# A change to a kernel

A Trainium2 kernel in raw Bass. Each change is traced through the code before it is run; then its result is given, and at the end why.

## The inputs

From the reference program:

~~~python
D_MODEL = 1024
BATCH = 1
SEQ = 128
DEPTH = 1
DEC_BATCH = 1
DEC_SEQ = 1024
PAST_LEN = 128
GRID_W = 64
HEAD_DIM = 64
ATTN_WIDTH = D_MODEL // 2
N_HEADS = ATTN_WIDTH // HEAD_DIM
N_KV_HEADS = max(N_HEADS // 4, 1)
Q_PER_KV = N_HEADS // N_KV_HEADS
KV_WIDTH = N_KV_HEADS * HEAD_DIM
CONV_WIDTH = D_MODEL - ATTN_WIDTH
CONV_K = 3
WINDOW = 128
BLOCK = 128
ROPE_BASE = 10000.0
AXIS_DIM = HEAD_DIM // 2
N_FREQ = AXIS_DIM // 2
N_GROUPS = 4
EXPERTS_PER_GROUP = 8
N_EXPERTS = N_GROUPS * EXPERTS_PER_GROUP
TOP_K = 2
D_EXPERT = D_MODEL // 4
IN_WIDTH = ATTN_WIDTH + 2 * KV_WIDTH + 3 * CONV_WIDTH
EPS = 1e-6
NEG = -1e30
SCALE = HEAD_DIM ** -0.5
kernel_name = "hybrid_swa_shortconv_hmoe_diffusion_step"
_drawn_inputs = setup_inputs
def setup_inputs(seed: int = 0) -> dict:
    key = jax.random.key(seed)
    ks = jax.random.split(key, 32)
    f32 = jnp.float32
    def nrm(k, shape, scale):
        return jax.random.normal(k, shape, f32) * scale
    L, D = DEPTH, D_MODEL
    return {
        "x_prompt": nrm(ks[0], (BATCH, SEQ, D), 1.0),
        "x_sample": nrm(ks[1], (DEC_BATCH, DEC_SEQ, D), 1.0),
        "cache_k": nrm(ks[2], (DEC_BATCH, DEPTH, PAST_LEN, N_KV_HEADS, HEAD_DIM), 1.0),
        "cache_v": nrm(ks[3], (DEC_BATCH, DEPTH, PAST_LEN, N_KV_HEADS, HEAD_DIM), 1.0),
        "c": nrm(ks[4], (DEC_BATCH, D), 1.0),
        "c_ctx": nrm(ks[5], (D,), 1.0),
        "w_mod": nrm(ks[6], (L, D, 6 * D), 0.5 * D ** -0.5),
        "b_mod": nrm(ks[7], (L, 6 * D), 0.02),
        "norm1_g": 1.0 + nrm(ks[8], (L, D), 0.02),
        "w_in": nrm(ks[9], (L, D, IN_WIDTH), D ** -0.5),
        "conv_w": nrm(ks[10], (L, CONV_K, CONV_WIDTH), CONV_K ** -0.5),
        "conv_b": nrm(ks[11], (L, CONV_WIDTH), 0.02),
        "sink": nrm(ks[12], (L, N_HEADS), 0.5),
        "attn_out_g": 1.0 + nrm(ks[13], (L, ATTN_WIDTH), 0.02),
        "conv_out_g": 1.0 + nrm(ks[14], (L, CONV_WIDTH), 0.02),
        "w_o": nrm(ks[15], (L, ATTN_WIDTH + CONV_WIDTH, D), (ATTN_WIDTH + CONV_WIDTH) ** -0.5),
        "norm2_g": 1.0 + nrm(ks[16], (L, D), 0.02),
        "w_coarse": nrm(ks[17], (L, D, N_GROUPS), D ** -0.5),
        "b_coarse": nrm(ks[18], (L, N_GROUPS), 0.01),
        "w_fine": nrm(ks[19], (L, D, N_EXPERTS), D ** -0.5),
        "b_fine": nrm(ks[20], (L, N_EXPERTS), 0.01),
        "w_gate": nrm(ks[21], (L, N_EXPERTS, D, D_EXPERT), D ** -0.5),
        "w_up": nrm(ks[22], (L, N_EXPERTS, D, D_EXPERT), D ** -0.5),
        "w_down": nrm(ks[23], (L, N_EXPERTS, D_EXPERT, D), D_EXPERT ** -0.5),
        "final_g": 1.0 + nrm(ks[24], (D,), 0.02),
    }
def setup_inputs(seed=0):
    import zlib
    import numpy as np
    out = dict(_drawn_inputs(seed))
    spreads = {}
    factors = {'norm1_g': 3.063,
     'conv_b': 8.0,
     'sink': 64.0,
     'attn_out_g': 8.0,
     'conv_out_g': 5.815,
     'norm2_g': 3.738,
     'b_coarse': 6.193,
     'b_fine': 8.0,
     'final_g': 8.106,
     'cache_k': 8.0,
     'cache_v': 8.0}
    for name, (base, spread) in spreads.items():
        noise = np.random.default_rng([zlib.crc32(name.encode()), seed]).standard_normal(out[name].shape)
        drawn = base * np.exp(spread * noise) if base else spread * noise
        out[name] = __import__('jax').numpy.asarray(drawn.astype(out[name].dtype))
    for name, factor in factors.items():
        out[name] = (out[name] * factor).astype(out[name].dtype)
    return out
~~~

## The kernel

This version passes the check below. Parts that the changes do not touch are left out, as marked.

~~~python
import concourse.bass as bass
from concourse import mybir
from contextlib import ExitStack
import numpy as np
P = 128
D = 1024
KD = D // P
N_LAT, N_CTX = 1024, 128
T = N_LAT + N_CTX
NT = T // P
NB = N_LAT // P
HD = 64
KV = 2
QG = 4
H = KV * QG
CG = 4
GROUPS, PER_GROUP = 4, 8
NE = GROUPS * PER_GROUP
TOPK = 2
FE = 256
# ... lines 21 to 30 left out
def build(nc, a):
# ... lines 32 to 35 left out
    ds = bass.ds
    root = ExitStack()
    def allocator(stack, side="left"):
        def sb(name, shape, dt=F32):
            return stack.enter_context(nc.sbuf_tensor(name, shape, dt, side=side))
        return sb
    def sem(name):
        return root.enter_context(nc.semaphore(name))
    class Chain:
        def __init__(self, eng, name):
            self.eng, self.sem, self.count = eng, sem(name), 0
        def link(self, ins):
            ins.then_inc(self.sem, 1)
            self.count = self.count + 1
            self.eng.wait_ge(self.sem, self.count)
# ... lines 51 to 54 left out
    def raw(ap):
        return ap.bitcast(F32)
# ... lines 57 to 61 left out
    with root:
        sb = allocator(root)
        PS = root.enter_context(nc.psum_tensor("PS", [P, 8, 512], F32))
# ... lines 65 to 69 left out
        before = sb("before", [P, P])
# ... lines 71 to 79 left out
        stack24 = ExitStack()
        sb24 = allocator(stack24)
        cat = sb24("cat", [P, KD, T])
        HALF, FC = KD // 2 * 2 * FE, FE // P
        def expert_weights(stack, suffix=""):
            return (allocator(stack)("gu_lo" + suffix, [P, 3, 2, HALF], F32R),
# ... lines 86 to 91 stand in the diff
            w_gu = allocator(same)("w_gu", [P, 3, 2, HALF])
        with ExitStack() as same:
            sb3 = allocator(same)
            wo_hi = sb3("wo_hi", [P, KD, D], F32R)
# ... lines 96 to 108 left out
            total = sb3("total", [P, 2, H])
# ... lines 110 to 118 left out
        folded = sb12("folded", [P, 2, 32])
# ... lines 120 to 134 left out
        s_folding = sem("s_folding")
# ... lines 136 to 174 left out
        s_masked = sem("s_masked")
        s_exp = sem("s_exp")
# ... lines 177 to 183 left out
        s_wog = sem("s_wog")
        s_wohi = sem("s_wohi")
# ... lines 186 to 196 left out
        with ExitStack() as st:
# ... lines 198 to 253 left out
            NBLK = NT
            NSTEP = NBLK * QG
# ... lines 256 to 334 left out
            def att_gpsimd(pool):
                for n in range(2):
                    pool.wait_ge(s_wi[n], 16)
                    pool.tensor_scalar(w_hi[n][:], w_raw[n][:], 1.0, 1.0, ALU.mult,
                                       ALU.mult).then_inc(s_whi, 1)
# ... lines 340 to 350 left out
                for c in range(2):
                    pool.dma_start(folded[:, c, :], mod_parts[c, :].rearrange("(q n) -> q n", n=32)
# ... lines 353 to 355 left out
                pool.wait_ge(s_foldin, 48)
                gain = norm2_fold[64:96, :].unsqueeze(1).to_broadcast([32, 2, 32])
                pool.tensor_tensor(gained[64:96, :, :], folded[64:96, :, :], gain,
                                   ALU.mult).then_inc(s_folding, 1)
# ... lines 360 to 368 stand in the diff
                    pool.dma_start(mod_g2[0, c * D:(c + 1) * D].rearrange("(q n) -> q n", n=32),
                                   folded[96:P, c, :]).then_inc(s_modrows, 16)
                pool.wait_ge(s_modrows, 64)
                def gain_rows(c):
                    pool.wait_ge(s_wo[c % 2], 16 * (c // 2 + 1))
                    pool.wait_ge(s_wohi, c + 1)
                    pool.tensor_scalar(wo_raw[c % 2][:], wo_raw[c % 2][:], out_g[:, c:c + 1], 1.0,
                                       ALU.mult, ALU.mult).then_inc(s_wog, 1)
                def low_rows(c, half):
                    cols = slice(half * 512, half * 512 + 512)
                    pool.wait_ge(s_wog, c + 1)
                    pool.tensor_tensor(wo_lo[:, c, cols], wo_raw[c % 2][:, cols], raw(wo_hi[:, c, cols]),
                                       ALU.subtract).then_inc(s_wolo, 1)
# ... lines 382 to 396 left out
            def att_scalar(act):
# ... lines 398 to 401 left out
                def square(t):
# ... lines 403 to 409 left out
                    act.activation(ssq[b][:, 1:2], ssq[b][:, 0:1], ACT.Sqrt, bias=eps_col[:],
                                   scale=1.0 / D).then_inc(s_std, 1)
                def high(n):
                    act.wait_ge(s_wi[n % 2], 16 * (n // 2 + 1))
                    act.wait_ge(s_proj, n - 1)
                    act.activation(w_hi[n % 2][:], w_raw[n % 2][:], ACT.Copy).then_inc(s_whi, 1)
# ... lines 416 to 420 left out
                def h_head(k):
                    act.activation(h_hi[:, k, 0:HEAD], cat[:, k, 0:HEAD], ACT.Copy,
                                   scale=s1[:, 0, k:k + 1]).then_inc(s_hhi, 1)
                def h_tail(k):
                    for c, tok in TAILS:
                        act.activation(h_hi[:, k, tok], cat[:, k, tok], ACT.Copy,
                                       scale=s1[:, c, k:k + 1]).then_inc(s_hhb, 1)
                def shift_high(half):
                    act.wait_ge(s_mcol, half + 3)
                    act.activation(h_hi[:, 4 * half:4 * half + 4, T:T + 2],
                                   PS[:, 6 + half, 0:8].rearrange("p (k c) -> p k c", c=2),
                                   ACT.Copy).then_inc(s_shifthi, 1)
# ... lines 433 to 465 left out
                def evict(s, out):
                    b = taken_a[0] % 2
                    act.activation(bias_a[:, b, :], shift_of(s), ACT.Copy).then_inc(s_abias, 1)
# ... lines 469 to 478 left out
                for n in range(2, NCONV):
# ... lines 480 to 487 left out
                    if n % 3 == 2:
                        act.wait_ge(s_taken, 2 * g + 1)
                        act.activation(y_sb[:], u_sb[:], ACT.Identity, bias=conv_b[:, g:g + 1],
                                       scale=conv_w[:, 3 * g + 1:3 * g + 2]).then_inc(s_y0, 1)
# ... lines 492 to 528 left out
                def wo_high(c):
                    act.wait_ge(s_wo[c % 2], 16 * (c // 2 + 1))
                    act.activation(wo_hi[:, c, :], wo_raw[c % 2][:], ACT.Copy,
                                   scale=out_g[:, c:c + 1]).then_inc(s_wohi, 1)
# ... lines 533 to 548 left out
            def att_vector(dve):
# ... lines 550 to 722 left out
                def rope_half(h):
                    cols = slice(h * 512, h * 512 + 512)
# ... lines 725 to 816 left out
            def att_tensor(pe):
                def turn(t):
# ... lines 819 to 823 left out
                    cols = xn[t % 2][:].rearrange("p (q k) -> p k q", k=KD)
# ... lines 825 to 971 left out
                def score(m):
                    b, g = m // QG, m % QG
                    if m >= 2:
                        pe.wait_ge(s_masked, 2 * m - 2)
# ... lines 976 to 1082 left out
        s_zero = sem("s_zero")
# ... lines 1084 to 1086 left out
        s_wd = [sem(f"s_wd{i}") for i in range(3)]
        stack45 = ExitStack()
        sb45 = allocator(stack45, "right")
        slotf = sb45("slotf", [P, TOPK, NT])
        entry = sb45("entry", [P, TOPK, NT, 2, NE])
        tab = sb45("tab", [P, NE], I32)
# ... lines 1093 to 1098 stand in the diff
            sb4 = allocator(st, "right")
            with ExitStack() as same:
                allocator(same, "right")("below_xrows", [P, 3 * D])
                xrows = allocator(same, "right")("xrows", [P, 3, D])
            with ExitStack() as same:
                allocator(same, "right")("below_gu_hi", [P, 6 * D])
                gu_hi0 = allocator(same, "right")("gu_hi0", [P, 2, HALF], F32R)
# ... lines 1106 to 1133 left out
            tot = sb4("tot", [P, NE])
# ... lines 1135 to 1149 left out
            def mix_sync(sp):
# ... lines 1151 to 1153 left out
                def load_d(n):
                    sp.dma_start(w_d[:, n % 3, :], a["w_down"][n]).then_inc(s_wd[n % 3], 16)
# ... lines 1156 to 1195 left out
            def mix_gpsimd(pool):
                def fold_squares(t):
                    pool.wait_ge(s_csq, t + 1)
                    four = csq[:].rearrange("p (g c) n -> p g c n", g=2)
                    pool.tensor_tensor(four[:, :, 0:2, :], four[:, :, 0:2, :],
                                       four[:, :, 2:4, :], ALU.add).then_inc(s_folded, 1)
                    pool.wait_ge(s_folded, 2 * t + 1)
                    pool.tensor_tensor(four[:, :, 0, :], four[:, :, 0, :],
                                       four[:, :, 1, :], ALU.add).then_inc(s_folded, 1)
# ... lines 1205 to 1220 left out
            def mix_scalar(act):
                def prepare(t):
                    act.wait_ge(s_o, t + 1)
                    act.activation(csq[:], tile(cat, t), ACT.Square).then_inc(s_csq, 1)
                    if t > 1:
                        prepare_high(t)
                def prepare_high(t):
                    act.activation(cat_hi[t % 2][:], tile(cat, t), ACT.Copy).then_inc(s_chi, 1)
                def group_std(t):
# ... lines 1230 to 1232 left out
                    act.activation(gstd[:], PS[:, 6 if t else 7, 0:2 * P:P], ACT.Sqrt, bias=eps_col[:],
                                   scale=2.0 / D).then_inc(s_gstd, 1)
# ... lines 1235 to 1250 left out
                def root(bias, scale_of, t):
                    act.activation(xss[:, 1:2], scale_of, ACT.Sqrt, bias=bias,
                                   scale=1.0 / D).then_inc(s_xstd, 1)
                def body(t):
# ... lines 1255 to 1261 left out
                    act.activation(halves(att[:]), ATT_BANKS, ACT.Copy,
                                   scale=grs[:, 0:1]).then_inc(s_att, 1)
# ... lines 1264 to 1275 left out
                def last_att(i):
# ... lines 1277 to 1279 left out
                    act.activation(att[:, HALF_COLS[i]], PS[:, i, :], ACT.Copy,
                                   scale=grs[:, 0:1]).then_inc(s_att, 1)
# ... lines 1282 to 1314 left out
            def mix_vector(dve):
                chain.eng = dve
                link = chain.link
# ... lines 1318 to 1384 left out
                def choose(b):
# ... lines 1386 to 1391 left out
                    dve.tensor_tensor(ce[:, tiles, :], coarse, spread(cmax[:, tiles], GROUPS),
                                      ALU.subtract).then_inc(s_rdve, 1)
# ... lines 1394 to 1405 left out
                    dve.tensor_tensor(both[:, tiles, :], oh[:, 0, tiles, :], oh[:, 1, tiles, :],
                                      ALU.add).then_inc(s_both, 1)
# ... lines 1408 to 1452 left out
                def add_table(b):
# ... lines 1454 to 1457 left out
                    else:
                        dve.wait_ge(s_tabread, b)
                        dve.tensor_tensor(tabacc[:], PS[:, 7, TABLE:TABLE + 2 * NE], tabacc[:],
                                          ALU.add).then_inc(s_tabread, 1)
# ... lines 1462 to 1474 left out
                def low_weights(h):
                    dve.wait_ge(s_hi, h + 1)
                    dve.tensor_tensor(gu_lo[:, 0, h, :], w_gu[:, 0, h, :], raw(gu_hi0[:, h, :]),
                                      ALU.subtract).then_inc(s_lo, 1)
# ... lines 1479 to 1489 left out
                dve.tensor_scalar(xss[:, 4:5], xss[:, 0:1], 1.0 / D, float(EPS),
                                  ALU.mult, ALU.add).then_inc(s_bias, 1)
# ... lines 1492 to 1504 left out
                link(dve.tensor_tensor(tot[:], PS[:, 1, 0:NE], tabacc[:, 0:NE], ALU.add))
                dve.tensor_scalar(no_slot[:], tot[:], 0.0, float(BIG), ALU.is_equal, ALU.mult
                                  ).then_inc(s_empty, 1)
                dve.wait_ge(s_empty, 1)
                dve.scalar_tensor_tensor(tab[:], tot[:], -1.0, no_slot[:], ALU.add, ALU.add
# ... lines 1510 to 1512 left out
                                  ).then_inc(s_tab, 1)
                weigh(6, 3, 3)
                low_weights(0)
# ... lines 1516 to 1521 stand in the diff
                dve.wait_ge(s_gatesum, 1)
                dve.tensor_tensor(gtab[:], PS[:, 2, 0:NE], tabacc[:, NE:2 * NE], ALU.add
                                  ).then_inc(s_tab, 1)
                low_weights(1)
            def main_group(pe, t, n, g):
# ... lines 1527 to 1533 left out
                if t == 0:
                    pe.wait_ge(s_masked, 2 * NT * QG - 2 + 2 * g)
# ... lines 1536 to 1554 left out
            def mix_tensor(pe):
# ... lines 1556 to 1652 left out
                placed(PS[:, 1, 0:NE], 3, slice(0, 1), first=False).then_inc(s_tabps, 1)
                pe.wait_ge(s_gate, 4)
                placed(PS[:, 2, 0:NE], 2, slice(1, 2), final=False)
                placed(PS[:, 2, 0:NE], 3, slice(1, 2), first=False).then_inc(s_gatesum, 1)
# ... lines 1657 to 1659 left out
        s_g2row = sem("s_g2row")
# ... lines 1661 to 1665 left out
        s_xhi = sem("s_xhi")
        s_xlo = sem("s_xlo")
        s_gu = sem("s_gu")
        s_silu = sem("s_silu")
# ... lines 1670 to 1675 stand in the diff
        s_shift = sem("s_shift")
        s_odone = sem("s_odone")
        s_oid = sem("s_oid")
# ... lines 1679 to 1685 stand in the diff
        s_heldhot, heldhot_base = s_hlb, 2 * KD
        s_yhi, yhi_base = s_hhi, KD
        s_ylo, ylo_base = s_s1, 4
        s_blend = sem("s_blend")
        s_x3, x3_base = s_tap, 4 * CG
# ... lines 1691 to 1695 left out
        LAP = (NE + 2) // 3
        HELD = NE - 1
        ORDER = [4, 5, 0, 1, 8, 6, 2, 3, 7]
        DVE_SUM = ORDER[1]
# ... lines 1700 to 1705 stand in the diff
            with ExitStack() as same:
                match = allocator(same, "right")("match", [P, TOPK, NT, P])
            sb6("xrows_again", [P, 3, D])
            sb6("gu_hi0_again", [P, 2, HALF], F32R)
            gu_hi = [gu_hi0, sb6("gu_hi1", [P, 2, HALF], F32R)]
            xT_hi = sb6("xT_hi", [P, 2, KD, P], F32R)
            xT_lo = sb6("xT_lo", [P, 2, KD, P], F32R)
            silu_g = sb6("silu_g", [P, FE])
            act_a = sb6("act_a", [P, FE])
# ... lines 1715 to 1720 stand in the diff
            fss = sb6("fss", [P, NT, 3])
            held_id = sb6("held_id", [P, 1])
            held_hi, held_lo = gu_hi[1][:, 0, 0:D], gu_hi[1][:, 1, 0:D]
            def held_rows(t):
# ... lines 1725 to 1741 left out
            with nc.Block() as block:
                @block.sync
                def _(sp):
# ... lines 1745 to 1750 left out
                    def load_d(n):
                        sp.dma_start(w_d[:, n % 3, :], a["w_down"][n]).then_inc(s_wd[n % 3], 16)
                    sp.wait_ge(s_gx[0], 16)
                    sp.dma_start(g2row[:].rearrange("p c n -> p (c n)"),
                                 mod_g2.to_broadcast([P, 2 * D])).then_inc(s_g2row, 16)
# ... lines 1756 to 1759 left out
                    for n in range(NE):
# ... lines 1761 to 1764 left out
                        if 1 <= n and n + 2 < NE:
                            sp.wait_ge(s_down, n)
                            load_d(n + 2)
                    def one_round(r):
                        def one_expert(e, m):
# ... lines 1770 to 1773 left out
                            sp.dma_start(w_d[:, 0, :],
                                         a["w_down"][ds(e, 1)].rearrange("a p n -> (a p) n")
                                         ).then_inc(s_wd[0], 16)
# ... lines 1777 to 1780 left out
                    sp.wait_ge(s_zero, 16)
                    for b in range(2):
                        sp.wait_ge(s_out[b], 16 * (NE // 2 - b))
                    for t in ORDER:
                        if t < 6:
                            sp.wait_ge(s_gu, 2 * (NE - [2, 1, 3][t // 2] + 1))
                        else:
                            sp.wait_ge(s_down, NE - [2, 1, 3][t - 6] + 1)
                        sp.dma_start(yt[:, t, :, :].rearrange("p k n -> p (k n)"),
                                     y_rows[2 * t * P:2 * (t + 1) * P, :].rearrange(
                                         "(p k) n -> p (k n)", k=TOPK)).then_inc(s_yt[t], 16)
# ... lines 1792 to 1797 left out
                def _(pool):
# ... lines 1799 to 1801 left out
                    pool.memset(yrows[:, 1, :], 0.0).then_inc(s_yclear, 1)
                    pool.wait_ge(s_yclear, yclear_base + 1)
                    pool.indirect_dma_start(
# ... lines 1805 to 1807 left out
                        oob_is_err=False).then_inc(s_zero, 16)
# ... lines 1809 to 1815 left out
                    def scatter(n):
                        pool.wait_ge(s_y, n + 1)
                        pool.indirect_dma_start(
# ... lines 1819 to 1821 left out
                            oob_is_err=False).then_inc(s_out[n % 2], 16)
# ... lines 1823 to 1828 left out
                    for b in range(2):
                        pool.wait_ge(s_out[b], 16 * (NE // 2 - b))
                    pool.sem_inc(s_odone, 1)
                    def one_round(r):
                        pool.wait_ge(s_tab, 4 * r + 8)
                        pool.sem_inc(s_pass, 1)
                        def one_expert(e, m):
                            pool.tensor_copy(oid[:, 0:1], tabg[:, ds(e, 1)]).then_inc(s_oid, 1)
                            pool.tensor_copy(oid[:, 1:2], tab[:, ds(e, 1)]).then_inc(s_oid, 1)
# ... lines 1838 to 1845 left out
                            pool.indirect_dma_start(
# ... lines 1847 to 1849 left out
                                oob_is_err=False).then_inc(s_out[0], 16)
                            pool.wait_ge(s_out[0], 16 * NE // 2 + 16 * m + 16)
# ... lines 1852 to 1854 left out
                    for t in POOL_SUMS:
                        pool.wait_ge(s_yt[t], yt_base + 16)
                        pool.tensor_tensor(yt[:, t, 0, :], yt[:, t, 0, :], yt[:, t, 1, :],
                                           ALU.add).then_inc(s_psum, 1)
                @block.scalar
                def _(act):
# ... lines 1861 to 1869 left out
                    def xhigh(n):
# ... lines 1871 to 1873 left out
                        act.activation(banked(xT_hi[:, n % 2, :, :]), PS[:, 3:5, :], ACT.Copy
                                       ).then_inc(s_xhi, 1)
                    def silu(n):
                        act.wait_ge(s_gu, 2 * n + 2)
                        if n >= 1:
                            act.wait_ge(s_a, n)
                        act.activation(silu_g[:], PS[:, n % 2, 0:FE], ACT.Silu).then_inc(s_silu, 1)
                    def turned(n):
# ... lines 1882 to 1890 stand in the diff
                    act.wait_ge(s_turnx, 1)
                    act.activation(xT_hi[:, 0, 4:8, :].rearrange("p k n -> p (k n)"), PS[:, 4, :],
                                   ACT.Copy).then_inc(s_xhi, 1)
# ... lines 1894 to 1912 stand in the diff
                        def one_expert(e, m):
                            act.wait_ge(s_wgu[0][0], 16 * LAP + 16 * m + 16)
                            act.activation(gu_hi[0][:], w_gu[:, 0, :, :], ACT.Copy
                                           ).then_inc(s_hi, 1)
                            act.wait_ge(s_turnx, NE + m + 1)
                            act.activation(banked(xT_hi[:, 0, :, :]), PS[:, 3:5, :], ACT.Copy
                                           ).then_inc(s_xhi, 1)
                            act.wait_ge(s_gu, 2 * NE + m + 1)
                            act.activation(silu_g[:], PS[:, 0, 0:FE], ACT.Silu).then_inc(s_silu, 1)
                            act.wait_ge(s_turna, NE + m + 1)
                            act.activation(aT[:, 0, :, :], PS[:, 2, 0:FE].rearrange(
                                "p (c n) -> p c n", c=FC), ACT.Copy).then_inc(s_aT, 1)
# ... lines 1925 to 1929 left out
                    act.wait_ge(s_out[0], 16 * NE // 2)
                    act.wait_ge(s_ylo, ylo_base + 1)
                    for i, t in enumerate(ORDER):
                        act.wait_ge(s_x3, x3_base + i + 1)
# ... lines 1934 to 1936 left out
                        act.activation(fss[:, t, 1:2], fss[:, t, 0:1], ACT.Sqrt, bias=eps_col[:],
                                       scale=1.0 / D).then_inc(s_fstd, 1)
                @block.vector
                def _(dve):
# ... lines 1941 to 1944 left out
                    link = chain.link
                    def low(n, h):
                        dve.wait_ge(s_hi, 2 * n + h + 1)
                        dve.tensor_tensor(gu_lo[:, n % 3, h, :], w_gu[:, n % 3, h, :],
                                          raw(gu_hi[n % 2][:, h, :]), ALU.subtract
                                          ).then_inc(s_lo, 1)
                    def xlow(n):
                        dve.wait_ge(s_xhi, n + 1)
                        dve.tensor_tensor(banked(xT_lo[:, n % 2, :, :]), PS[:, 3:5, :],
                                          banked(raw(xT_hi[:, n % 2, :, :])),
                                          ALU.subtract).then_inc(s_xlo, 1)
                    def product(n):
                        dve.wait_ge(s_silu, n + 1)
                        if n >= 1:
                            dve.wait_ge(s_turna, n)
# ... lines 1960 to 1973 stand in the diff
                        dve.tensor_tensor(halves(yrows[:, n % 2, :]), PS[:, 5:7, :],
                                          halves(yrows[:, n % 2, :]), ALU.mult).then_inc(s_y, 1)
                    def place(k):
                        return dve.tensor_tensor(
                            match[:, k, :, :], tiles(slot_id[:]), spread(slotf[:, k, :], P),
                            ALU.is_equal).then_inc(s_match, 1)
                    def read_table(done):
                        dve.wait_ge(s_tabps, done + 2)
                        dve.tensor_scalar(empty[:], PS[:, 7, 0:NE], 0.0, float(BIG), ALU.is_equal,
                                          ALU.mult).then_inc(s_empty, 1)
                        dve.wait_ge(s_empty, done)
                        dve.scalar_tensor_tensor(tab[:], PS[:, 7, 0:NE], -1.0, empty[:], ALU.add,
                                                 ALU.add).then_inc(s_tab, 1)
                        dve.wait_ge(s_tab, 4 * done - 3)
# ... lines 1988 to 1993 stand in the diff
                    dve.tensor_tensor(xT_lo[:, 0, 0:4, :].rearrange("p k n -> p (k n)"), PS[:, 3, :],
                                      raw(xT_hi[:, 0, 0:4, :]).rearrange("p k n -> p (k n)"),
                                      ALU.subtract).then_inc(s_frontlo, 1)
                    dve.wait_ge(s_xhi, 1)
                    dve.tensor_tensor(xT_lo[:, 0, 4:8, :].rearrange("p k n -> p (k n)"), PS[:, 4, :],
                                      raw(xT_hi[:, 0, 4:8, :]).rearrange("p k n -> p (k n)"),
                                      ALU.subtract).then_inc(s_xlo, 1)
                    low(1, 0)
                    xlow(1)
                    dve.wait_ge(s_g2row, 16)
# ... lines 2004 to 2025 stand in the diff
                        dve.scalar_tensor_tensor(
                            held_rows(t), slot_id[:], float(t * P),
                            held_id[:].to_broadcast([P, P]), ALU.add, ALU.is_equal
                            ).then_inc(s_heldhot, 1)
                    out(NE - 1)
                    dve.wait_ge(s_yhi, yhi_base + 1)
                    dve.tensor_tensor(held_lo, yrows[:, HELD % 2, :], raw(held_hi),
                                      ALU.subtract).then_inc(s_ylo, 1)
                    def one_round(r):
                        dve.wait_ge(s_odone, NE * r + 1)
                        dve.tensor_scalar(slotf[:], slotf[:], float(P), None, ALU.subtract
# ... lines 2037 to 2041 left out
                        def one_expert(e, m):
                            dve.wait_ge(s_odone, m + 1)
                            dve.tensor_copy(ogate[:], gtab[:, ds(e, 1)]).then_inc(s_ogate, 1)
                            dve.wait_ge(s_hi, 2 * NE + m + 1)
                            dve.tensor_tensor(gu_lo[:, 0, :, :], w_gu[:, 0, :, :],
                                              raw(gu_hi[0][:]), ALU.subtract
                                              ).then_inc(s_lo, 1)
                            dve.wait_ge(s_xhi, NE + m + 1)
                            dve.tensor_tensor(banked(xT_lo[:, 0, :, :]), PS[:, 3:5, :],
                                              banked(raw(xT_hi[:, 0, :, :])), ALU.subtract
                                              ).then_inc(s_xlo, 1)
                            dve.wait_ge(s_silu, NE + m + 1)
                            dve.wait_ge(s_ogate, 2 * m + 1)
# ... lines 2055 to 2066 stand in the diff
                                              halves(yrows[:, 0, :]), ALU.mult).then_inc(s_y, 1)
                        dve.wait_ge(s_tab, 4 * r + 8)
                        dve.sem_inc(s_pass, 1)
                        each_expert(dve, r, one_expert)
                    overflow(dve, one_round)
# ... lines 2072 to 2080 stand in the diff
                        dve.wait_ge(s_fr, fr_base + i + 1)
                        dve.scalar_tensor_tensor(yt[:, t, 0, :], yt[:, t, 0, :], fss[:, t, 2:3],
                                                 fg[:], ALU.mult, ALU.mult).then_inc(s_fin, 1)
                    dve.wait_ge(s_p7, p7_base + 16)
                    dve.wait_ge(s_yt[DVE_SUM], yt_base + 16)
                    dve.tensor_tensor(yt[:, DVE_SUM, 0, :], yt[:, DVE_SUM, 0, :],
                                      yt[:, DVE_SUM, 1, :], ALU.add).then_inc(s_dsum, 1)
# ... lines 2088 to 2093 left out
                def _(pe):
# ... lines 2095 to 2097 left out
                    def turn_x(n):
# ... lines 2099 to 2101 left out
                        cols = xrows[:, n % 3, :].rearrange("p (q k) -> p k q", k=KD)
# ... lines 2103 to 2108 left out
                    def products(o, hi, lo, x, h):
                        for k in range(4):
                            cols = slice(k * 2 * FE, (k + 1) * 2 * FE)
# ... lines 2112 to 2127 left out
                    def turn_a(n):
# ... lines 2129 to 2131 left out
                        cols = act_a[:].rearrange("p (q c) -> p c q", c=FC)
                        for c in range(FC):
                            o = n % 2 * FE + c * P
                            last = pe.transpose(PS[:, 2, o:o + P], cols[:, c, :], ident[:])
                        last.then_inc(s_turna, 1)
                    def down(n):
                        pe.wait_ge(s_aT, n + 1)
                        pe.wait_ge(s_wd[n % 3], 16 * (n // 3 + 1))
# ... lines 2140 to 2149 stand in the diff
                            for t in range(NT):
                                last = pe.matmul(
                                    PS[:, 7, 0:2 * NE], match[:, k, t, :],
                                    entry[:, k, t, :, :].rearrange("p a e -> p (a e)"),
                                    start=k == 0 and t == 0, stop=k == TOPK - 1 and t == NT - 1)
                        last.then_inc(s_tabps, 1)
                    turn_x(0)
                    for n in range(NE):
                        if n == HELD:
# ... lines 2159 to 2173 left out
                    def one_round(r):
                        pe.wait_ge(s_match, 2 * r + PLACED + 2)
                        table()
                        def one_expert(e, m):
                            pe.wait_ge(s_gx[0], 16 * LAP + 16 * m + 16)
                            cols = xrows[:, 0, :].rearrange("p (q k) -> p k q", k=KD)
# ... lines 2180 to 2196 left out
                            pe.wait_ge(s_wd[0], 16 * LAP + 16 * m + 16)
                            for half in range(2):
                                for c in range(FC):
                                    cols = slice(c * D + half * 512, c * D + half * 512 + 512)
# ... lines 2201 to 2203 left out
                            last.then_inc(s_down, 1)
# ... lines 2205 to 2208 left out
                    def from_rows(i, t, first):
                        if t in POOL_SUMS:
                            pe.wait_ge(s_psum, psum_base + POOL_SUMS.index(t) + 1)
# ... lines 2212 to 2223 left out
                    def from_held(i, t, first):
                        pe.wait_ge(s_heldhot, heldhot_base + t + 1)
                        pe.wait_ge(s_ylo, ylo_base + 1)
                        for half in range(2):
                            cols = slice(half * 512, half * 512 + 512)
# ... lines 2229 to 2236 left out
                    for i, t in enumerate(ORDER):
                        if i >= 4:
                            pe.wait_ge(s_x3, x3_base + i - 3)
# ... lines 2240 to 2247 left out
def kernel(**inputs):
# ... lines 2249 to 2251 left out
    def cols(v, n=P):
# ... lines 2253 to 2285 left out
    free, before, after = np.zeros((P, P)), np.where(m >= q, 0, NEG), np.where(m <= q, 0, NEG)
# ... lines 2287 to 2327 left out
~~~

## The check

Each version is built for the chip and then run in the instruction-level simulator with its race detector on. The run must end, and the outputs must be finite and agree with the reference within bounds. A version can fail by a data race, a semaphore race, a deadlock, NaN or inf, wrong values, a read of memory that it has not written, or a refusal by the build. The simulator fills memory that was never written with NaN and refuses most reads of bytes that still belong to an earlier tile.

## Change 1, to the kernel above

~~~diff
--- before.py
+++ after.py
@@ -86,6 +86,10 @@
                     allocator(stack)("w_d" + suffix, [P, 3, FC * D]))
         with ExitStack() as same:
             gu_lo, w_d = expert_weights(same)
+        with ExitStack() as same:
+            sbw = allocator(same)
+            sbw("below_wd_lo", [P, 3, 2, HALF])
+            wd_lo = sbw("wd_lo", [P, 3, FC * D], F32R)
         with ExitStack() as same:
             yt = allocator(same)("yt", [P, NT, TOPK, D])
         with ExitStack() as same:
@@ -360,9 +364,7 @@
                 pool.wait_ge(s_folding, 1)
                 pool.tensor_tensor(folded[64:96, :, :], gained[64:96, :, :], gain,
                                    ALU.add).then_inc(s_folding, 1)
-                pool.tensor_tensor(folded[96:P, 1, :], folded[96:P, 1, :], folded[96:P, 0, :],
-                                   ALU.subtract).then_inc(s_folding, 1)
-                pool.wait_ge(s_folding, 3)
+                pool.wait_ge(s_folding, 2)
                 for c in range(2):
                     pool.dma_start(mod_rows[c, :].rearrange("(q n) -> q n", n=32),
                                    folded[0:96, c, :]).then_inc(s_modrows, 16)
@@ -1093,6 +1095,7 @@
         tabg = sb45("tabg", [P, NE], I32)
         gtab = sb45("gtab", [P, NE])
         of_ctx = sb45("of_ctx", [P, NE])
+        no_ctx = sb45("no_ctx", [P, NE])
         tabacc = sb45("tabacc", [P, 2 * NE])
         count = sb45("count", [P, 1], I32)
         with ExitStack() as st:
@@ -1516,6 +1519,7 @@
                 counted(6, 3, PS[:, 0, 3 * NE:6 * NE])
                 link(dve.tensor_reduce(countf[:], run[:, NT, :], AX, ALU.max))
                 dve.tensor_copy(count[:], countf[:]).then_inc(s_count, 1)
+                dve.tensor_scalar(no_ctx[:], tot[:], float(TOPK * N_LAT), None, ALU.is_le)
                 dve.tensor_scalar(of_ctx[:], tot[:], float(TOPK * N_LAT), None, ALU.is_gt
                                   ).then_inc(s_tab, 1)
                 dve.wait_ge(s_count, 1)
@@ -1670,6 +1674,10 @@
         s_a = sem("s_a")
         s_turna = sem("s_turna")
         s_aT = sem("s_aT")
+        s_aThi, aThi_base = s_wohi, KD
+        s_aTlo, aTlo_base = s_wog, KD
+        s_dhi, dhi_base = s_exp, 2 * NSTEP
+        s_dlo, dlo_base = s_masked, 2 * NSTEP
         s_down = sem("s_down")
         s_y = sem("s_y")
         s_out = [sem(f"s_out{i}") for i in range(2)]
@@ -1679,7 +1687,7 @@
         s_ogate = sem("s_ogate")
         s_yt, yt_base = [*s_xload, s_mod_bias, s_cvec, s_ident, *s_rows], 16
         s_sum, sum_base = s_proj, IN_CHUNKS
-        s_psum, psum_base = s_folding, 3
+        s_psum, psum_base = s_folding, 2
         s_yclear, yclear_base = s_modclear, 1
         s_dsum, dsum_base = s_modp, 4
         s_heldid, heldid_base = s_hlo, KD
@@ -1700,6 +1708,9 @@
         POOL_SUMS = ORDER[2:7]
         with ExitStack() as st:
             expert_weights(st, "_held")
+            wd_hi = allocator(st)("wd_hi", [P, D], F32R)
+            aT_hi = allocator(st)("aT_hi", [P, 2, P], F32R)
+            aT_lo = allocator(st)("aT_lo", [P, 2, P], F32R)
             sb6 = allocator(st, "right")
             g2row = sb6("g2row", [P, 2, D])
             fg = sb6("fg", [P, D])
@@ -1715,6 +1726,7 @@
             aT = sb6("aT", [P, 2, FC, P])
             yrows = sb6("yrows", [P, 2, D])
             octx = sb6("octx", [P, 1])
+            onot = sb6("onot", [P, 1])
             empty = sb6("empty", [P, NE])
             oid = sb6("oid", [P, 2], I32)
             ogate = sb6("ogate", [P, 1])
@@ -1882,9 +1894,24 @@
                         act.wait_ge(s_turna, n + 1)
                         if n >= 2:
                             act.wait_ge(s_down, n - 1)
-                        act.activation(aT[:, n % 2, :, :], PS[:, 2, n % 2 * FE:n % 2 * FE + FE]
-                                       .rearrange("p (c n) -> p c n", c=FC), ACT.Copy
+                        act.activation(aT[:, n % 2, 1, :],
+                                       PS[:, 2, n % 2 * FE + P:n % 2 * FE + FE], ACT.Copy
                                        ).then_inc(s_aT, 1)
+                        act.activation(aT_hi[:, n % 2, :], PS[:, 2, n % 2 * FE:n % 2 * FE + P],
+                                       ACT.Copy).then_inc(s_aThi, 1)
+                    def down_high(n):
+                        act.wait_ge(s_wd[n % 3], 16 * (n // 3 + 1))
+                        if n:
+                            act.wait_ge(s_down, n)
+                        act.activation(wd_hi[:], w_d[:, n % 3, 0:D], ACT.Copy).then_inc(s_dhi, 1)
+                    def blend(n):
+                        if n >= 2:
+                            act.wait_ge(s_out[n % 2], 16 * (n // 2))
+                        if n == 1:
+                            act.wait_ge(s_zero, 16)
+                        act.activation(yrows[:, n % 2, :], g2row[:, 0, :], ACT.Identity,
+                                       bias=of_ctx[:, n:n + 1], scale=no_ctx[:, n:n + 1]
+                                       ).then_inc(s_blend, 1)
                     act.wait_ge(s_front, front_base + 1)
                     act.activation(xT_hi[:, 0, 0:4, :].rearrange("p k n -> p (k n)"), PS[:, 3, :],
                                    ACT.Copy).then_inc(s_fronthi, 1)
@@ -1894,19 +1921,27 @@
                     high(1, 0)
                     xhigh(1)
                     high(1, 1)
+                    act.wait_ge(s_g2row, 16)
                     for n in range(NE):
                         if n >= 1:
+                            down_high(n - 1)
                             turned(n - 1)
                         if n == 0:
                             silu(0)
                         if n + 2 < NE:
                             high(n + 2, 0)
+                        if n == HELD:
+                            blend(n - 1)
                         if n:
                             silu(n)
                         if n + 2 < NE:
                             xhigh(n + 2)
                             high(n + 2, 1)
+                        if 1 <= n < HELD:
+                            blend(n - 1)
+                    down_high(NE - 1)
                     turned(NE - 1)
+                    blend(NE - 1)
                     act.wait_ge(s_y, HELD + 1)
                     act.activation(held_hi, yrows[:, HELD % 2, :], ACT.Copy).then_inc(s_yhi, 1)
                     def one_round(r):
@@ -1960,14 +1995,15 @@
                         dve.scalar_tensor_tensor(act_a[:], silu_g[:], gtab[:, n:n + 1],
                                                  PS[:, n % 2, FE:2 * FE], ALU.mult, ALU.mult
                                                  ).then_inc(s_a, 1)
-                    def blend(n):
-                        if n >= 2:
-                            dve.wait_ge(s_out[n % 2], 16 * (n // 2))
-                        if n == 1:
-                            dve.wait_ge(s_zero, 16)
-                        dve.scalar_tensor_tensor(yrows[:, n % 2, :], g2row[:, 1, :], of_ctx[:, n:n + 1],
-                                                 g2row[:, 0, :], ALU.mult, ALU.add
-                                                 ).then_inc(s_blend, 1)
+                    def down_low(n):
+                        dve.wait_ge(s_dhi, dhi_base + n + 1)
+                        dve.tensor_tensor(wd_lo[:, n % 3, 0:D], w_d[:, n % 3, 0:D], raw(wd_hi[:]),
+                                          ALU.subtract).then_inc(s_dlo, 1)
+                    def turned_low(n):
+                        dve.wait_ge(s_aThi, aThi_base + n + 1)
+                        dve.tensor_tensor(aT_lo[:, n % 2, :], PS[:, 2, n % 2 * FE:n % 2 * FE + P],
+                                          raw(aT_hi[:, n % 2, :]), ALU.subtract
+                                          ).then_inc(s_aTlo, 1)
                     def out(n):
                         dve.wait_ge(s_blend, n + 1)
                         dve.wait_ge(s_down, n + 1)
@@ -1988,6 +2024,8 @@
                         dve.tensor_scalar(tabg[:], tab[:], 1, None, ALU.logical_shift_right
                                           ).then_inc(s_tab, 1)
                         dve.tensor_copy(gtab[:], PS[:, 7, NE:2 * NE]).then_inc(s_tab, 1)
+                        dve.tensor_scalar(no_ctx[:], PS[:, 7, 0:NE], float(TOPK * N_LAT), None,
+                                          ALU.is_le)
                         dve.tensor_scalar(of_ctx[:], PS[:, 7, 0:NE], float(TOPK * N_LAT), None,
                                           ALU.is_gt).then_inc(s_tab, 1)
                     dve.wait_ge(s_fronthi, fronthi_base + 1)
@@ -2004,22 +2042,24 @@
                     for n in range(NE):
                         if n >= 2:
                             out(n - 2)
+                        if n >= 1:
+                            down_low(n - 1)
                         if n + 1 < NE:
                             low(n + 1, 1)
                         if n == 0:
                             product(0)
+                        if n >= 1:
+                            turned_low(n - 1)
                         if n + 2 < NE:
                             low(n + 2, 0)
                         if n == HELD:
-                            blend(n - 1)
                             out(n - 1)
                         if n:
                             product(n)
                         if n + 2 < NE:
                             xlow(n + 2)
-                        if 1 <= n < HELD:
-                            blend(n - 1)
-                    blend(NE - 1)
+                    down_low(NE - 1)
+                    turned_low(NE - 1)
                     dve.tensor_copy(held_id[:], tabg[:, HELD:HELD + 1]).then_inc(s_heldid, 1)
                     dve.wait_ge(s_heldid, heldid_base + 1)
                     for t in range(NT):
@@ -2055,12 +2095,12 @@
                             dve.scalar_tensor_tensor(act_a[:], silu_g[:], ogate[:],
                                                      PS[:, 0, FE:2 * FE], ALU.mult, ALU.mult
                                                      ).then_inc(s_a, 1)
+                            dve.tensor_copy(onot[:], no_ctx[:, ds(e, 1)])
                             dve.tensor_copy(octx[:], of_ctx[:, ds(e, 1)]).then_inc(s_ogate, 1)
                             dve.wait_ge(s_ogate, 2 * m + 2)
                             dve.sem_inc(s_pass, 1)
-                            dve.scalar_tensor_tensor(yrows[:, 0, :], g2row[:, 1, :], octx[:],
-                                                     g2row[:, 0, :], ALU.mult, ALU.add
-                                                     ).then_inc(s_blend, 1)
+                            dve.tensor_scalar(yrows[:, 0, :], g2row[:, 0, :], onot[:], octx[:],
+                                              ALU.mult, ALU.add).then_inc(s_blend, 1)
                             dve.wait_ge(s_blend, NE + m + 1)
                             dve.wait_ge(s_down, NE + m + 1)
                             dve.tensor_tensor(halves(yrows[:, 0, :]), PS[:, 5:7, :],
@@ -2072,9 +2112,14 @@
                     def combine(i, t):
                         x = yt[:, t, 0, :].rearrange("p (k n) -> p k n", k=KD)
                         dve.wait_ge(s_sum, sum_base + i + 1)
-                        dve.tensor_tensor(x, PS[:, 2 * (i % 4):2 * (i % 4) + 2, :].rearrange(
-                            "p a (k n) -> p (a k) n", n=P), cat[:, :, t * P:(t + 1) * P], ALU.add
-                            ).then_inc(s_x3, 1)
+                        total = PS[:, 2 * (i % 4):2 * (i % 4) + 2, :].rearrange(
+                            "p a (k n) -> p (a k) n", n=P)
+                        if t == NT - 1:
+                            link(dve.tensor_tensor(x, total, g2row[:, 1, :].rearrange(
+                                "p (k n) -> p k n", k=KD), ALU.mult))
+                            total = x
+                        dve.tensor_tensor(x, total, cat[:, :, t * P:(t + 1) * P], ALU.add
+                                          ).then_inc(s_x3, 1)
                     def finish(i, t):
                         dve.wait_ge(s_fstd, fstd_base + i + 1)
                         dve.reciprocal(fss[:, t, 2:3], fss[:, t, 1:2]).then_inc(s_fr, 1)
@@ -2140,10 +2185,19 @@
                         if n >= 1:
                             pe.wait_ge(s_y, n)
                         for half in range(2):
-                            for c in range(FC):
-                                cols = slice(c * D + half * 512, c * D + half * 512 + 512)
-                                last = pe.matmul(PS[:, 5 + half, :], aT[:, n % 2, c, :],
-                                                 w_d[:, n % 3, cols], start=c == 0, stop=c == FC - 1)
+                            cols = slice(D + half * 512, D + half * 512 + 512)
+                            pe.matmul(PS[:, 5 + half, :], aT[:, n % 2, 1, :], w_d[:, n % 3, cols],
+                                      start=True, stop=False)
+                        pe.wait_ge(s_aTlo, aTlo_base + n + 1)
+                        pe.wait_ge(s_dlo, dlo_base + n + 1)
+                        for half in range(2):
+                            cols = slice(half * 512, half * 512 + 512)
+                            o = PS[:, 5 + half, :]
+                            pe.matmul(o, aT_hi[:, n % 2, :], wd_hi[:, cols], start=False, stop=False)
+                            pe.matmul(o, aT_hi[:, n % 2, :], wd_lo[:, n % 3, cols], start=False,
+                                      stop=False)
+                            last = pe.matmul(o, aT_lo[:, n % 2, :], wd_hi[:, cols], start=False,
+                                             stop=True)
                         last.then_inc(s_down, 1)
                     def table():
                         for k in range(TOPK):
~~~

### Trace

**Step 1. Hunks in order.**
- Allocation: `wd_lo` [P,3,FC*D] F32R, placed on the left above a pad of [P,3,2,HALF].
- Fold: the subtraction on `folded[96:P,1,:]` goes; `s_folding` ends at 2.
- New `no_ctx` [P,NE], written beside `of_ctx`.
- Aliases: `s_aThi`=`s_wohi`+8, `s_aTlo`=`s_wog`+8, `s_dhi`=`s_exp`+72, `s_dlo`=`s_masked`+72; `psum_base` 3→2.
- New `wd_hi`, `aT_hi`, `aT_lo` (left) and `onot` (right).
- Scalar: `turned` is split, `down_high` is added, and `blend` moves here.
- Vector: `down_low` and `turned_low` are added and `blend` is removed; overflow blend and table reread change.
- `combine` multiplies tile 8 by `g2row[:,1,:]`.
- Tensor: `down` becomes fp32 for c=1 plus three F32R products for c=0.

**Step 2. Does `wd_lo` overwrite live data?** HALF = 8//2·2·256 = 2048. `gu_lo` takes 3·2·2048·4 = 49152 B, and `w_d` follows with 24576 B. The pad is also 49152 B, so `wd_lo` occupies exactly the bytes of `w_d`. `down_low` therefore runs in place: `wd_lo[:, n % 3, 0:D] = w_d[:, n % 3, 0:D] - wd_hi`. Input and output elements coincide, and a two-tensor operation has no 2-port mode, so no half is overwritten early. Columns D:2D stay raw for the c=1 matmul. The same scheme already holds for `w_gu` and `gu_lo`.

Refill: `load_d(n + 2)` waits `s_down >= n`, meaning `down(n-1)` is done, and its slot is (n-1)%3. That `down` waited `s_dlo`, which follows `s_dhi`. So the Scalar read, Vector rewrite and Tensor read all precede the load.

**Step 3. Single-buffered `wd_hi`.** `down_high(n)` waits `s_down >= n`. At n=0 there is no earlier reader. At n=1 it waits for `down(0)`, whose `s_dlo` wait covers Vector's read. At n=31 it waits 31. For `aT_hi` and `aT[n%2]`, `turned(n)` waits `s_down >= n-1`, so `down(n-2)` is finished. `aT_lo` has no wait of its own on `s_down`, but `turned_low(n)` waits for `s_aThi`, which is incremented after Scalar's wait.

**Step 4. PSUM bank 2 now has two reading engines. Can they collide, or meet the next transpose?** Scalar issues the c=1 copy first and the `aT_hi` copy second; only the second raises `s_aThi`. Scalar's queue is strict FIFO, so Vector's `turned_low` starts after both copies. The next write of bank 2 is `turn_a(n+1)`, which must follow `product(n+1)` through `act_a`. Its wait lines are left out, but the data source requires `s_a`. Vector issues `turned_low(n)` before `product(n+1)`, and its queue is also strict FIFO. Both reads therefore come before the write.

**Step 5. Banks 5 and 6.** `down(n)` waits `s_y >= n` before writing. The c=1 matmuls use `start=True`, once in bank 5 and once in bank 6. The Trainium skill's PSUM page says that this clear covers the whole bank in the written quadrants. All later matmuls use `start=False`, so each bank holds one open group and no partial sum is lost. `s_down` sits on the last matmul, and `out` waits for it. Both c=0 operands are F32R in all three products.

**Step 6. Semaphore bases.** `wo_high` and `gain_rows` run over KD = 8 rows, which fits base 8. `main_group` waits for `s_masked` up to 2·36-2+2 = 72, which fits 72. The producer of `s_exp` is left out, so its total of 72 is not confirmed by a printed line. The fold now raises `s_folding` twice and its wait is 2; `psum_base` agrees.

**Step 7. The moved blend.** The removed Vector code carried waits on `s_out` and `s_zero`; both reappear on Scalar, which also waits `s_g2row >= 16`. `blend(2)` waits `s_out[0] >= 16`, so scatter 0 has read row 0. `blend(30)` waits 240, the 15 scatters 0..28; `blend(31)` waits 240 on the odd semaphore, scatters 1..29. `out(n)` waits `s_blend >= n+1`, which orders Vector behind Scalar's write. Does Scalar see finished `of_ctx` and `no_ctx`? The first `blend` follows `turned(0)`, which depends on `s_turna`, hence on `product(0)`, which Vector issues after writing both.

**Step 8. Can the new waits close a cycle?** In trip n, Scalar waits for `down(n-2)`, which needs only Vector and Scalar work of trip n-1 and `out(n-3)` from the start of Vector's trip n-1. Vector's trip n already waits for `down(n-2)` at its first call. `blend(n-1)` at the end of Scalar's trip n needs scatter n-3, hence `out(n-3)`, already issued. At n=31 Vector runs `down_low(30)` and `turned_low(30)` before `out(30)`; Scalar runs `down_high(30)`, `turned(30)`, `blend(30)` before `silu(31)`. So `down(30)` can finish before `out(30)` needs it. After the loop the calls for 31 depend on `down(30)` and `turn_a(31)`. Tensor's loop body is left out, but no printed wait points backwards.

**Step 9. Values.** A latent slot gives g2·1+0; a context slot gives g2·0+1 = 1. Slots above 2048 are exactly tile 8, where `combine` multiplies the sum, held expert included, by row 1. With the subtraction gone, row 1 is the full context gate. `link` waits between the multiply and the add. `s_x3` rises once, after the bank was read. An empty slot has tot = 0, hence `no_ctx` = 1 and a finite row.

**Step 10. Overflow path.** `onot` has no increment of its own, but the `octx` copy behind it on the same queue does, and the wait on that precedes the use. `no_ctx` likewise has `of_ctx` behind it.

**Step 11. Space.** The printed last-phase tensors: left 36864+73728+6144 = 116736 B; right about 86300 B; the carried right-side tables about 5600 B. That is about 208600 B of roughly 212992. The remainder must hold the root tensors, most of them left out, so the total cannot be closed. New growth is about 6.3 KB, and splitting only half of `w_d` keeps it small.

**Step 12. Weighing.** No printed line yields a fault. The riskiest new access is Vector's second read of bank 2, closed by `dve.wait_ge(s_aThi, aThi_base + n + 1)` and by its place before `product`. Residual doubts are the unseen space total and the count of `s_exp`. The forecast is a pass.

Verdict before the run: it passes the check (chance of passing: 79 in 100).

### Result

The version passed the check. It also gave the right result on a Trainium2 chip.

## Why change 1 passed

A near version failed with a data race:

~~~text
PsumBankConflict: PSUM bank conflict (core 0): DVE READ(PS) and the earlier Activation READ(PS) both use PSUM bank 2, partitions 0-31, and nothing orders them: the earlier instruction is Activation instruction #322 and engine DVE is only synchronized with Activation instructions through #321.
Prior Instruction I-1888 : ACT Activation out=[dt.float32@aT_set+128:[[512, 128], [1, 128]]] in=[dt.float32@PS_set+1152:[[4096, 128], [1, 128]], 0, 1, 0] func=ActivationFunctionType.Copy  update:S[s_aT]++1
[cut]
~~~

From that version to this one:

~~~diff
--- before.py
+++ after.py
@@ -1895,9 +1895,9 @@
                         if n >= 2:
                             act.wait_ge(s_down, n - 1)
-                        act.activation(aT_hi[:, n % 2, :], PS[:, 2, n % 2 * FE:n % 2 * FE + P],
-                                       ACT.Copy).then_inc(s_aThi, 1)
                         act.activation(aT[:, n % 2, 1, :],
                                        PS[:, 2, n % 2 * FE + P:n % 2 * FE + FE], ACT.Copy
                                        ).then_inc(s_aT, 1)
+                        act.activation(aT_hi[:, n % 2, :], PS[:, 2, n % 2 * FE:n % 2 * FE + P],
+                                       ACT.Copy).then_inc(s_aThi, 1)
                     def down_high(n):
                         act.wait_ge(s_wd[n % 3], 16 * (n // 3 + 1))
~~~

The easiest place to break was PSUM bank 2, which Scalar and Vector now both read. The Trainium skill's PSUM page says two different engines must not access one bank and quadrant at once, reads against reads included, even at disjoint columns.

Here `turned` issues the `aT[:, n % 2, 1, :]` copy first and the `aT_hi` copy last. Only the last raises `s_aThi`, and Scalar's queue is strict FIFO by the same page. So `dve.wait_ge(s_aThi, aThi_base + n + 1)` puts `turned_low` after both reads.

The near version had the same two copies swapped. Its `s_aThi` came from the first copy, so Vector was "only synchronized with Activation instructions through #321". Nothing ordered Vector's read after instruction #322's read of bank 2. The message prints it as `PS_set+1152`, which is bank 2 (2·512) plus 128, and `update:S[s_aT]++1`: the c=1 copy for an even n, probably n = 0. The DVE reader is not printed by name; it is likely `turned_low` for the same n, whose wait is met by #321. The rule stands on both the skill page and the message; the order comes from the code.

Bank 2's next write is ordered too: `turned_low(n)` precedes `product(n+1)`, which produces the `act_a` that `turn_a(n+1)` transposes.

The trace in hindsight. Step 4 decided it: it noted that "only the second raises `s_aThi`" and drew Vector's start after both copies from FIFO order. The near version's message confirms that this order carries the weight. 

Recounted: 49152 B for `gu_lo`, 72 for `2 * NSTEP`, 240 for `blend(30)` and `blend(31)`, and about 208600 B for the printed tensors all agree.

Some steps rested on left-out lines: step 4 on the waits in `turn_a`, step 6 on the `s_exp` total and on the range of `g` in `main_group`, step 8 on Tensor's loop body, and step 11 on the root tensors. The pass settles the space doubt for the build and shows no fault from the `s_exp` base.

To carry over. When a change makes a second engine read a PSUM bank and quadrant that another engine reads in several instructions, check that the semaphore waited on is raised by the last of those instructions in its queue or by a later compute instruction there, even if the columns differ.
